# A change to a kernel

A Trainium2 kernel in Tile for eight cores. Each change is traced through the code before it is run; then its result is given, and at the end why.

## The inputs

From the reference program:

~~~python
D_MODEL = 1024
BATCH = 1
SEQ = 1024
DEPTH = 1
DEC_BATCH = 1
DEC_SEQ = 256
PAST_LEN = 128
ATTN_WIDTH = D_MODEL // 2
RWKV_WIDTH = D_MODEL - ATTN_WIDTH
ATTN_HEADS = 4
ATTN_QK_DIM = ATTN_WIDTH // (2 * ATTN_HEADS)
ATTN_V_DIM = 2 * ATTN_QK_DIM
RWKV_HEAD = 64
RWKV_HEADS = RWKV_WIDTH // RWKV_HEAD
DECAY_LORA = 32
AAA_LORA = 32
GATE_LORA = 96
ATTN_COLS = 3 * ATTN_WIDTH
RWKV_COLS = 3 * RWKV_WIDTH + 2 * DECAY_LORA + 2 * AAA_LORA + GATE_LORA
IN_COLS = ATTN_COLS + RWKV_COLS
RWKV_SPLITS = tuple(int(s) for s in np.cumsum([RWKV_WIDTH] * 3 + [DECAY_LORA] * 2 + [AAA_LORA] * 2 + [GATE_LORA])[:-1])
N_EXPERTS = 16
EXPERT_FF = 2 * D_MODEL
CAPACITY_FACTOR = 2
Q_BLOCK = 128
NORM_EPS = 1e-6
GN_EPS = 64e-5
kernel_name = 'hybrid_diffattn_rwkv7_ec_encoder'
_drawn_inputs = setup_float32
def setup_float32(seed: int = 0) -> dict:
    key = jax.random.key(0)
    ks = jax.random.split(key, 32)
    nrm = lambda i, shape, s: jax.random.normal(ks[i], shape, jnp.float32) * s
    L = DEPTH
    return {
        'x_prompt': nrm(0, (BATCH, SEQ, D_MODEL), 1.0),
        'x_sample': nrm(1, (DEC_BATCH, DEC_SEQ, D_MODEL), 1.0),
        'norm1_g': 1.0 + nrm(2, (L, D_MODEL), 0.02),
        'w_in': nrm(3, (L, D_MODEL, IN_COLS), D_MODEL ** -0.5),
        'lambda_qk': nrm(4, (L, 4, ATTN_QK_DIM), 0.1),
        'subln_g': 1.0 + nrm(5, (L, ATTN_V_DIM), 0.02),
        'shift_mu': jax.random.uniform(ks[6], (L, 2, RWKV_COLS), jnp.float32, 0.0, 0.5),
        'w0': jax.random.uniform(ks[7], (L, 2, RWKV_WIDTH), jnp.float32, -6.0, -0.5),
        'w2': nrm(8, (L, 2, DECAY_LORA, RWKV_WIDTH), 0.1 * DECAY_LORA ** -0.5),
        'a0': nrm(9, (L, 2, RWKV_WIDTH), 0.1),
        'a2': nrm(10, (L, 2, AAA_LORA, RWKV_WIDTH), 0.1 * AAA_LORA ** -0.5),
        'g2': nrm(11, (L, GATE_LORA, RWKV_WIDTH), GATE_LORA ** -0.5),
        'k_k': 0.85 + nrm(12, (L, RWKV_WIDTH), 0.02),
        'k_a': 1.0 + nrm(13, (L, RWKV_WIDTH), 0.02),
        'r_k': nrm(14, (L, RWKV_HEADS, RWKV_HEAD), 0.1),
        'lnx_w': 1.0 + nrm(15, (L, RWKV_WIDTH), 0.02),
        'lnx_b': nrm(16, (L, RWKV_WIDTH), 0.02),
        'w_out': nrm(17, (L, D_MODEL, D_MODEL), D_MODEL ** -0.5),
        'norm2_g': 1.0 + nrm(18, (L, D_MODEL), 0.02),
        'w_router': nrm(19, (L, D_MODEL, N_EXPERTS), D_MODEL ** -0.5),
        'w_gate': nrm(20, (L, N_EXPERTS, D_MODEL, EXPERT_FF), D_MODEL ** -0.5),
        'w_up': nrm(21, (L, N_EXPERTS, D_MODEL, EXPERT_FF), D_MODEL ** -0.5),
        'w_down': nrm(22, (L, N_EXPERTS, EXPERT_FF, D_MODEL), EXPERT_FF ** -0.5),
        'final_g': 1.0 + nrm(23, (D_MODEL,), 0.02),
    }
def setup_float32(seed=0):
    import zlib
    import numpy as np
    out = dict(_drawn_inputs(seed))
    spreads = {}
    factors = {'lambda_qk': 5.417,
     'subln_g': 3.793,
     'w2': 8.0,
     'a0': 3.12,
     'a2': 3.612,
     'k_k': 5.205,
     'k_a': 4.886,
     'lnx_w': 4.621,
     'lnx_b': 7.245,
     'norm2_g': 4.31,
     'final_g': 2.903}
    for name, (base, spread) in spreads.items():
        noise = np.random.default_rng([zlib.crc32(name.encode()), seed]).standard_normal(out[name].shape)
        drawn = base * np.exp(spread * noise) if base else spread * noise
        out[name] = __import__('jax').numpy.asarray(drawn.astype(out[name].dtype))
    for name, factor in factors.items():
        out[name] = (out[name] * factor).astype(out[name].dtype)
    return out
def setup_inputs():
    return {k: jnp.asarray(v).astype(jnp.bfloat16) for k, v in setup_float32(0).items()}
~~~

## The kernel

This version passes the check below. Parts that the changes do not touch are left out, as marked.

~~~python
import math
import concourse.bass as bass
from concourse import mybir
F32 = mybir.dt.float32
F16 = mybir.dt.float16
BF = mybir.dt.bfloat16
F32R = mybir.dt.float32r
A = mybir.AluOpType
AF = mybir.ActivationFunctionType
X = mybir.AxisListType.X
DBG = None
ALL = ("core_a", "core_b", "hbm")
def input_shard_spec():
    return {
        "w0": (None, None, ALL),
        "a0": (None, None, ALL),
        "w2": (None, None, None, ALL),
        "a2": (None, None, None, ALL),
        "g2": (None, None, ALL),
        "k_k": (None, ALL),
        "k_a": (None, ALL),
        "r_k": (None, ALL, None),
# ... lines 23 to 28 left out
NT = 1280
NCH = 20
K0 = math.exp(-0.5) * 0.5
def bc(ap, axis, n):
    a = ap.unsqueeze(axis)
    shp = list(a.shape)
    shp[axis] = n
    return a.broadcast_to(shp)
def kernel(tc, ins, outs):
    nc = tc.nc
    v, s, g, pe, sy = nc.vector, nc.scalar, nc.gpsimd, nc.tensor, nc.sync
    groups = [list(range(8))]
    pid = nc.partition_id()
    def dbg(name, ap):
        if DBG is not None:
            t = nc.dram_tensor("dbg_" + name, list(ap.shape), ap.dtype)
            nc.gpsimd.dma_start(t[tuple(slice(None) for _ in ap.shape)], ap)
            DBG.append("dbg_" + name)
# ... lines 47 to 50 left out
    NB = {"pe": 3, "pt": 3, "pa": 2}
    cyc = ["pe", "pt", "pa", "pe", "pt", "pa", "pe", "pt"]
    cnt = [0]
    def ps(tag=None):
        if tag is None:
            tag = cyc[cnt[0] % 8]
            cnt[0] += 1
        return psp.tile([128, 512], F32, name=tag, tag=tag, bufs=NB[tag])
    ident32 = cp.tile([128, 128], F32, name="ident32")
# ... lines 60 to 62 left out
    ident16 = cp.tile([128, 128], F16, name="ident16")
    v.tensor_copy(ident16[:], ident32[:])
    i64 = cp.tile([128, 64], F32, name="i64")
    v.tensor_tensor(i64[:], ident32[:, 0:64], ident32[:, 64:128], op=A.add)
    ii16 = cp.tile([128, 2, 64], F16, name="ii16")
    v.tensor_copy(ii16[:], bc(i64[:], 1, 2))
    ones_r = cp.tile([128, 128], F32R, name="ones_r")
    v.memset(ones_r[:].bitcast(F32), 1.0)
    ones32 = cp.tile([128, 128], F32, name="ones32")
    v.memset(ones32[:], 1.0)
    ones16 = cp.tile([128, 128], F16, name="ones16")
    v.memset(ones16[:], 1.0)
    mk = cp.tile([128, 128], F32, name="mk")
# ... lines 76 to 81 left out
    m0 = cp.tile([128, 8, 64], F32, name="m0")
    v.memset(m0[:], 1.0)
    v.memset(m0[:, :, 0:1], 0.0)
    neghalf = cp.tile([128, 16], F32, name="neghalf")
    v.memset(neghalf[:], -0.5)
    k0c = cp.tile([128, 1], F32, name="k0c")
    v.memset(k0c[:], K0)
    lnh = cp.tile([128, 1], F32, name="lnh")
    v.memset(lnh[:], -math.log(2.0))
    n1g = cp.tile([128, 8], BF, name="n1g")
    s.dma_start(n1g[:], ins["norm1_g"][0, :].rearrange("(k p) -> p k", p=128))
    n1f = cp.tile([128, 8], F32, name="n1f")
    v.tensor_copy(n1f[:], n1g[:])
    prm = cp.tile([128, 32], BF, name="prm")
    v.memset(prm[:], 0.0)
    PW0, PA0, PKK, PKA = 0, 1, 2, 3
    PMU = 4
    PRK = 20
    mu = ins["shift_mu"]
    muT = mu[0].rearrange("a c -> c a")
    lbd = cp.tile([128, 128], BF, name="lbd")
    v.memset(lbd[:], 0.0)
    g2t = cp.tile([128, 64], BF, name="g2t")
    lnw = cp.tile([128, 2, 64], BF, name="lnw")
    def param_loads():
        for h in range(2):
            s.dma_start(prm[64 * h:64 * h + 64, PMU:PMU + 2], muT[bass.ds(pid * 64 + 512 * h, 64), :])
        s.dma_start(prm[:, PMU + 4:PMU + 6], muT[1536:1664, :])
        s.dma_start(prm[0:64, PMU + 2:PMU + 4], muT[bass.ds(pid * 64 + 1024, 64), :])
        for d in range(2):
            s.dma_start(lbd[64 + 32 * d:96 + 32 * d, 64 * d:64 * d + 64], ins["a2"][0, d, :, :])
    def param_loads1():
        for (c, nm) in ((PW0, "w0"), (PA0, "a0")):
            sy.dma_start(prm[:, c:c + 1], ins[nm][0].rearrange("d c -> (d c)").unsqueeze(1))
        for (c, nm) in ((PKK, "k_k"), (PKA, "k_a")):
            for d in range(2):
                sy.dma_start(prm[64 * d:64 * d + 64, c:c + 1], ins[nm][0, :].unsqueeze(1))
        for d in range(2):
            sy.dma_start(lbd[32 * d:32 * d + 32, 64 * d:64 * d + 64], ins["w2"][0, d, :, :])
    def param_loads2():
        sy.dma_start(prm[0:96, PMU + 6:PMU + 8], muT[1664:1760, :])
        sy.dma_start(prm[0:64, PRK:PRK + 1], ins["r_k"][0, 0, :].unsqueeze(1))
        sy.dma_start(g2t[0:96, :], ins["g2"][0, :, :])
        sy.dma_start(lnw[:, 0, :], ins["lnx_w"][0:1, :].partition_broadcast(128))
        sy.dma_start(lnw[:, 1, :], ins["lnx_b"][0:1, :].partition_broadcast(128))
    sdp_ctx = tc.sbuf_pool(name="send", bufs=1)
    sdp = sdp_ctx.__enter__()
    snd = sdp.tile([128, 8, 192], F16, name="snd")
    snds = sdp.tile([128, 2, 192], F16, name="snds")
# ... lines 131 to 134 left out
    qa = mp.tile([128, NT], F16, name="qa")
    ka = mp.tile([128, 3, NT], F16, name="ka")
    bbd_ = [mp.tile([128, 8, 128], F32R, name="bbd"), mp.tile([128, 4, 128], F32R, name="bbd2")]
    kbd_ = [mp.tile([128, 8, 128], F32R, name="kbd"), mp.tile([128, 4, 128], F32R, name="kbd2")]
# ... lines 139 to 144 left out
    NW = 672
    C_RK, C_VQ, C_LO, C_XG, C_KA, C_VA = 0, 128, 256, 384, 480, 544
    wq = xp_.tile([128, 8, NW], BF, name="wq")
    xT = xp_.tile([128, 8, NT], F16, name="xT")
    win = ins["w_in"][0].rearrange("(k p) c -> p k c", p=128)
    param_loads()
    def ldw(dst, src, n):
        srcap = win[:, :, src:src + n] if isinstance(src, int) else win[:, :, bass.ds(src, n)]
        sy.dma_start(wq[:, :, dst:dst + n], srcap)
    xp, xs_ = ins["x_prompt"], ins["x_sample"]
    xn = []
    def ldx(t):
        xt = xp_.tile([128, 1024], BF, name="xn", bufs=6)
        sy.dma_start(xt[:], xp[0, 128 * t:128 * t + 128, :] if t < 8 else xs_[0, 128 * (t - 8):128 * (t - 8) + 128, :])
        xn.append(xt)
# ... lines 160 to 170 left out
    wr = cp.tile([128, 8, 16], BF, name="wr")
    sy.dma_start(wr[:], ins["w_router"][0].rearrange("(k p) f -> p k f", p=128))
    sgr = cp.tile([128, 1], BF, name="sgr")
    sy.dma_start(sgr[:], ins["subln_g"][0, :].unsqueeze(1))
    lq = cp.tile([128, 4, 64], BF, name="lq")
    sy.dma_start(lq[:], ins["lambda_qk"][0:1, :, :].partition_broadcast(128).rearrange("p a b c -> p (a b) c"))
    def zc(t):
        return t + 1 if t < 1024 else t + 3
    zrk = mp.tile([128, 1284], F16, name="zrk")
    zvq = mp.tile([128, 1284], F16, name="zvq")
    zlo = mp.tile([128, 1284], F16, name="zlo")
    zxg = mp.tile([128, 1284], F16, name="zxg")
# ... lines 183 to 185 left out
    va = mp.tile([128, 10, 130], F16, name="va")
    v.memset(va[:, :, 128:129], 1.0)
    dgs = []
    def warm(n, rhs, lhs=None, tag="pa"):
        p = ps(tag)
        for _ in range(n):
            pe.matmul(p[:], ones16[:] if lhs is None else lhs, rhs, start=True, stop=True)
    warm(4, xn[2][:, 0:512])
    warm(7, xn[3][:, 0:512])
    def stats(t):
        junk = xp_.tile([128, 1024], BF, name="junk", bufs=1)
        st = xp_.tile([128, 4], F32, name="st", bufs=4)
# ... lines 198 to 204 left out
        dg = xp_.tile([128, 128], F16, name="dg", bufs=6)
        v.tensor_scalar(dg[:], ident16[:], st[:, 2:3], None, op0=A.mult)
        dgs.append(dg)
    def transposes(si):
        t0, n = segs[si]
        for k in range(8):
            p = ps()
            for q in range(n // 128):
                t = t0 // 128 + q
                pe.matmul(p[:, 128 * q:128 * q + 128], xn[t][:, 128 * k:128 * k + 128], dgs[t][:], start=True, stop=True)
            if k % 2:
                v.tensor_scalar(xT[:, k, t0:t0 + n], p[:, 0:n], n1f[:, k:k + 1], None, op0=A.mult)
            else:
                s.activation(xT[:, k, t0:t0 + n], p[:, 0:n], AF.Copy, scale=n1f[:, k:k + 1])
    def proj(si, z, col, m, e, tag=None):
        t0, n = segs[si]
        p = ps(tag or ("pe" if e else "pt"))
        for k in range(8):
            pe.matmul(p[0:m, 0:n], wq[:, k, col:col + m], xT[:, k, t0:t0 + n], start=(k == 0), stop=(k == 7))
        if z is None:
            s.copy(ka[0:64, 0, t0:t0 + n], p[0:64, 0:n])
            for j in (1, 2):
                g.tensor_copy(ka[0:64, j, t0:t0 + n], ka[0:64, 0, t0:t0 + n])
        else:
            (s.copy if e else v.tensor_copy)(z[0:m, zc(t0):zc(t0) + n], p[0:m, 0:n])
    def inseg(si):
        t0, n = segs[si]
        for t in range(t0 // 128, (t0 + n) // 128):
            stats(t)
        transposes(si)
        proj(si, zlo, C_LO, 128, 0)
        proj(si, zrk, C_RK, 128, 1)
        proj(si, zvq, C_VQ, 128, 0)
    def inseg2(si):
        t0, n = segs[si]
        g.tensor_scalar(qa[0:64, t0:t0 + n], zvq[64:128, zc(t0):zc(t0) + n], 0.125, 0.0, op0=A.mult, op1=A.add)
        proj(si, None, C_KA, 64, 1, "pa")
        for t in range(t0 // 128, (t0 + n) // 128):
            p = ps("pa")
            for k in range(8):
                pe.matmul(p[:, 0:128], xT[:, k, 128 * t:128 * t + 128], wq[:, k, C_VA:C_VA + 128], start=(k == 0), stop=(k == 7))
            s.copy(va[:, t, 0:128], p[:, 0:128])
        proj(si, zxg, C_XG, 96, 1, "pa")
    prf = cp.tile([128, 32], F32, name="prf")
    w0h = cp.tile([128, 2], F32, name="w0h")
    ka2 = cp.tile([128, 2], F32, name="ka2")
    nkk = cp.tile([128, 1], F32, name="nkk")
    rk16 = cp.tile([128, 1], F16, name="rk16")
    coef = cp.tile([128, 4, 3], F32, name="coef")
    cen = cp.tile([128, 64], F32, name="cen")
    dvc = cp.tile([128, 3, 2, 64], F16, name="dvc")
    drk = cp.tile([128, 3, 128], F16, name="drk")
    dlo = cp.tile([128, 3, 128], F16, name="dlo")
    dxg = cp.tile([128, 3, 128], F16, name="dxg")
# ... lines 259 to 277 left out
    Ct = mp.tile([128, NCH, 4, 64], F16, name="Ct")
    GK = mp.tile([128, NCH, 2, 64], F16, name="GK")
    Vt = mp.tile([128, NCH, 64], F16, name="Vt")
    TX = mp.tile([128, NCH, 128], F16, name="TX")
    RP = mp.tile([128, NCH, 128], F16, name="RP")
    ST = mp.tile([128, NCH, 64], F16, name="ST")
    bon = mp.tile([128, 10], F32, name="bon")
    vraw = mp.tile([128, 10, 64], F16, name="vraw")
    g1t = mp.tile([128, 10, 64], F32, name="g1t")
    g2o = mp.tile([128, 10, 64], F32, name="g2o")
    def E(si):
        t0, n = segs[si]
        bbd, kbd = bbd_[si // 2], kbd_[si // 2]
        nch, nt, n0 = n // 64, n // 128, t0 // 64
        z0 = zc(t0)
        def shifted(p, dmat, z, k0, k1, m):
            for j, off in enumerate((0, -1, 1)):
                pe.matmul(p, dmat[k0:k1, j, 0:m], z[k0:k1, z0 + off:z0 + off + n], start=(j == 0), stop=(j == 2))
        pl = ps("pe")
        shifted(pl[:, 0:n], dlo, zlo, 0, 128, 128)
        l16 = wp.tile([128, 512], F16, name="l16")
# ... lines 299 to 303 left out
        tw = wp.tile([128, 8, 64], F32, name="tw")
        ta = wp.tile([128, 512], F32, name="ta")
# ... lines 306 to 308 left out
        tot = wp.tile([128, 8], F32, name="tot")
        v.tensor_reduce(tot[:, 0:nch], tw[:, 0:nch, :], axis=X, op=A.add)
        v.tensor_scalar(tot[:, 0:nch], tot[:, 0:nch], 64.0, None, op0=A.add)
        d1 = wp.tile([128, 8, 64], F32, name="d1")
# ... lines 313 to 315 left out
        P1 = wp.tile([128, 512], F32, name="P1")
        v.tensor_tensor_scan(P1[:, 0:n], m0[:, 0:nch, :].rearrange("p c t -> p (c t)"),
                             d1[:, 0:nch, :].rearrange("p c t -> p (c t)"), 0.0, op0=A.mult, op1=A.add)
        rf = wp.tile([128, 512], F32, name="rf")
        bf = wp.tile([128, 512], F32, name="bf")
        af = wp.tile([128, 512], F32, name="af")
# ... lines 322 to 325 left out
        et = wp.tile([128, 8], F32, name="et")
        s.activation(et[:, 0:nch], tot[:, 0:nch], AF.Exp, scale=-K0)
        AR = wp.tile([128, 8, 3, 64], F32R, name="AR", bufs=2)
# ... lines 329 to 331 left out
        k2 = wp.tile([128, 512], F32, name="k2")
        s.copy(k2[:, 0:n], pk[:, 0:n])
        sq = wp.tile([64, 512], F32R, name="sq")
# ... lines 335 to 338 left out
        nk = wp.tile([128, 8], F32, name="nk")
        v.tensor_scalar(nk[:, 0:nt], pss[:, 0:2 * nt].rearrange("p (t two) -> p t two", two=2)[:, :, 0], 1e-24, None, op0=A.max)
        g.tensor_tensor(nk[:, 4:4 + nt], nk[:, 0:nt], neghalf[:, 0:nt], op=A.pow)
        dk = wp.tile([128, 4, 128], F32R, name="dk")
# ... lines 343 to 347 left out
        kk = wp.tile([128, 512], F32, name="kk")
        v.scalar_tensor_tensor(out=kk[:, 0:n], in0=k2[:, 0:n], scalar=nkk[:, 0:1], in1=prb[:, 0:n],
                               op0=A.mult, op1=A.mult)
        kd = wp.tile([128, 512], F32, name="kd")
        v.tensor_scalar(kd[:, 0:n], ta[:, 0:n], ka2[:, 0:1], ka2[:, 1:2], op0=A.mult, op1=A.add)
        g.tensor_tensor(kd[:, 0:n], kd[:, 0:n], k2[:, 0:n], op=A.mult)
        bn = wp.tile([128, 512], F32, name="bn")
        v.scalar_tensor_tensor(out=bn[:, 0:n], in0=ta[:, 0:n], scalar=1.0, in1=kk[:, 0:n], op0=A.add, op1=A.mult)
        def c3(ap):
            return ap.rearrange("p (c t) -> p c t", t=64)
# ... lines 358 to 362 left out
        a16 = wp.tile([128, 8, 64], F16, name="a16", bufs=2)
        s.copy(a16[:, 0:nch, :], AR[:, 0:nch, 0, :].bitcast(F32))
        pr = ps("pe")
        shifted(pr[:, 0:n], drk, zrk, 0, 64, 128)
        v.tensor_tensor(AR[:, 0:nch, 1, :], c3(pr[:, 0:n]), c3(rf[:, 0:n]), op=A.mult)
        rkp = wp.tile([64, 512], F16, name="rkp")
# ... lines 369 to 380 left out
        for hs in range(2):
# ... lines 382 to 385 left out
    def Tg(si, st):
# ... lines 387 to 389 left out
        nch, nt, n0 = n // 64, n // 128, t0 // 64
# ... lines 391 to 408 left out
        Pj = wp.tile([128, 8, 64], F16, name="Pj", bufs=4)
        W = wp.tile([128, 8, 128], F16, name="W", bufs=4)
        Q = (slice(0, 64), slice(64, 128))
# ... lines 412 to 418 left out
        for lev in range(1, 6):
            Pn = wp.tile([128, 8, 64], F16, name="Pj", bufs=4)
            Wn = wp.tile([128, 8, 128], F16, name="W", bufs=4)
# ... lines 422 to 439 left out
        RT = wp.tile([128, 8, 64], F16, name="RT", bufs=2)
# ... lines 441 to 447 left out
        XA = wp.tile([128, 8, 128], F16, name="XA", bufs=2)
# ... lines 449 to 469 left out
    def run(*gens, lead=0):
        gens = list(gens)
        for _ in range(lead):
            next(gens[0])
        while gens:
            for g_ in list(gens):
                if next(g_, 0) == 0:
                    gens.remove(g_)
# ... lines 478 to 491 left out
    def gates():
        for (t0, n) in segs:
            p = ps("pe")
            for j, off in enumerate((0, -1, 1)):
                pe.matmul(p[0:96, 0:n], dxg[0:96, j, 0:96], zxg[0:96, zc(t0) + off:zc(t0) + off + n], start=(j == 0), stop=(j == 2))
            s.activation(sgf[:, t0:t0 + n], p[0:96, 0:n], AF.Tanh, scale=0.5)
            v.tensor_scalar(sgf[:, t0:t0 + n], sgf[:, t0:t0 + n], 0.5, 0.5, op0=A.mult, op1=A.add)
    def pre(q0, q1):
        nq = q1 - q0
        pg = ps("pe")
        for q in range(q0, q1):
            pe.matmul(pg[:, 64 * (q - q0):64 * (q - q0) + 64], sgf[0:96, 128 * q:128 * q + 128], g2t[0:96, :], start=True, stop=True)
        pgv = pg[:, 0:64 * nq].rearrange("p (q i) -> p q i", i=64)
        g1 = g1t[:, q0:q1, :]
        g2_ = g2o[:, q0:q1, :]
        v.tensor_tensor(g1, pgv, bc(lnw[:, 0, :], 1, nq), op=A.mult)
        g.tensor_tensor(g2_, vraw[:, q0:q1, :], bc(bon[:, q0:q1], 2, 64), op=A.mult)
        g.tensor_tensor(g2_, g2_, bc(lnw[:, 1, :], 1, nq), op=A.add)
        v.tensor_tensor(g2_, g2_, pgv, op=A.mult)
    def epi(q0, q1):
        nq = q1 - q0
        py = ps("pt")
# ... lines 514 to 520 left out
        y = wp.tile([128, 8, 64], F32, name="y", tag="sq")
        sm = wp.tile([128, 4, 8], F32, name="sm", bufs=2)
# ... lines 523 to 533 left out
    sgf = mp.tile([96, NT], F16, name="sgf")
    bd16 = cp.tile([128, 128], F16, name="bd16")
    def att_setup():
        nonlocal sg8, ls
        stb = cp.tile([128, 8], F32, name="stb")
        for c in range(8):
            g.memset(stb[:, c:c + 1], 2.0 ** (-2.0 * (c // 2 + 1)))
        slope = cp.tile([128, 1], F32, name="slope")
        v.tensor_copy(slope[:], stb[:, bass.ds(pid, 1)])
        nslope = cp.tile([128, 1], F32, name="nslope")
        v.tensor_scalar(nslope[:], slope[:], -1.0, None, op0=A.mult)
        sg8 = cp.tile([128, 1], F32, name="sg8")
        v.tensor_scalar(sg8[:], sgr[:], 0.8, None, op0=A.mult)
        lp = cp.tile([128, 2, 64], F32, name="lp")
        lqv = lq[:].rearrange("p (a b) c -> p a b c", b=2)
        v.tensor_tensor(lp[:], lqv[:, :, 0, :], lqv[:, :, 1, :], op=A.mult)
        ls = cp.tile([128, 4], F32, name="ls")
# ... lines 551 to 554 left out
        pos = wp.tile([128, NT], F16, name="pos", tag="pt")
        g.iota(pos[64:96, 0:1024], pattern=[[1, 1024]], base=0, channel_multiplier=0, allow_small_or_imprecise_dtypes=True)
        g.iota(pos[64:96, 1024:1280], pattern=[[1, 256]], base=0, channel_multiplier=0, allow_small_or_imprecise_dtypes=True)
        oh = cp.tile([128, 3], F32, name="oh")
# ... lines 559 to 562 left out
        cf = cp.tile([128, 8], F32, name="cf")
# ... lines 564 to 573 left out
        bd = cp.tile([128, 128], F32, name="bd")
# ... lines 575 to 577 left out
    def att1(q0, nq):
        T0, T = 128 * q0, 128 * nq
        mm = wp.tile([128, 8, 2], F32, name="mm", bufs=2)
# ... lines 581 to 597 left out
        nm = wp.tile([128, 8], F16, name="nm")
        mx = mm[:, 0:nq, 0]
        if nh == 2:
            mxt = wp.tile([128, 8], F32, name="mxt")
# ... lines 602 to 604 left out
        for hf in range(nh):
# ... lines 606 to 610 left out
    def att2(q0, nq, dstt):
        T0, T = 128 * q0, 128 * nq
        nh = (T + 511) // 512
        for hf in range(nh):
            a0, a1 = 512 * hf, min(T, 512 * hf + 512)
            n = a1 - a0
            pt = wp.tile([128, 8, 512], F16, name="pt", bufs=1)
# ... lines 618 to 631 left out
            for q in range(n // 128):
# ... lines 633 to 635 left out
                rc = wp.tile([128, 1], F32, name="rc")
# ... lines 637 to 651 left out
    wo = wap.tile([128, 8, 1024], BF, name="wo")
    sy.dma_start(wo[:], ins["w_out"][0].rearrange("(k p) f -> p k f", p=128))
    NA, NB_ = 4, 5
    def wsrc(i):
        e, r = divmod(i, 12)
        if r < 8:
            c = r // 2
            src = ins["w_up" if r % 2 else "w_gate"][0, e, :, 512 * c:512 * c + 512]
            return src.rearrange("(k p) f -> p k f", p=128)
        c = r - 8
        return ins["w_down"][0, e, 512 * c:512 * c + 512, :].rearrange("(k p) f -> p k f", p=128)
    wt = [None] * 24
    def wload(i, gate=None):
        pool, n = (wap, NA) if i % (NA + NB_) < NA else (wbp[0], NB_)
        w = pool.tile([128, 8, 512], BF, name="wch", bufs=n)
        if gate is not None:
            g.tensor_copy(w[:, 0, 0:1], gate)
        src = wsrc(i)
        dst = w[:] if i % 12 < 8 else w[:].rearrange("p k f -> p (k f)").rearrange("p (k f) -> p k f", k=4)
        sy.dma_start(dst, src)
        wt[i] = w
# ... lines 673 to 696 left out
    x2 = op_.tile([128, 1024], F32, name="x2")
    x2s = op_.tile([32, 1024], F32, name="x2s")
    gfr = op_.tile([128, 1024], BF, name="gfr")
# ... lines 700 to 703 left out
    ep = ectx.__enter__()
    HG = ep.tile([128, 8, 1024], F16, name="HG", tag="YP")
    HS = ep.tile([128, 2, 1024], F16, name="HS", tag="YS")
    AFg = ep.tile([128, 8, 2], F32, name="AFg")
    AFs = ep.tile([128, 2, 2], F32, name="AFs")
    rctx = tc.sbuf_pool(name="rt", bufs=2, reuse_waits="tile", side="right")
    rp = rctx.__enter__()
    octx2 = tc.sbuf_pool(name="own2", bufs=2, reuse_waits="tile")
    ow = octx2.__enter__()
    AT = ow.tile([128, 8, 192], F16, name="AT", bufs=1)
    ATs = ow.tile([32, 8, 192], F16, name="ATs", bufs=1)
    g2r = ow.tile([128, 1024], BF, name="g2r", bufs=1)
    sy.dma_start(g2r[:], ins["norm2_g"][0:1, :].partition_broadcast(128))
    xo = ow.tile([128, 1024], BF, name="xo", bufs=1)
    sy.dma_start(xo[:], xp[0, bass.ds(pid * 128, 128), :])
    xos = ow.tile([32, 1024], BF, name="xos", bufs=1)
    for j in range(2):
        sy.dma_start(xos[16 * j:16 * j + 16, :], xs_[0, bass.ds(pid * 16 + 128 * j, 16), :])
    ccx = tc.collective(replica_groups=groups, shared_outs=[ATs[:], AT[:], AFg[:], AFs[:], HS[:], HG[:]], sems=6)
    cc = ccx.__enter__()
    if True:
        i1 = cc.remote_dma_broadcast_einops(AT[:], snd[:], remote_sem=cc.sems[1], rearrange="R p S f -> S p R f")
        i0 = cc.remote_dma_broadcast_einops(ATs[:], snds[:], remote_sem=cc.sems[0], rearrange="R (S p) j f -> S (j p) R f", sizes={"j": 2, "p": 16})
        cc.wait_inc(cc.sems[1], i1, acquire=[AT[:]])
        cc.wait_inc(cc.sems[0], i0, acquire=[ATs[:]])
    catT = ow.tile([128, 8, 160], F16, name="catT", bufs=1)
    h2T = ow.tile([128, 8, 160], F16, name="h2T", bufs=1)
    h2 = ow.tile([128, 1024], F16, name="h2", bufs=1)
    h2s = ow.tile([32, 1024], F16, name="h2s", bufs=1)
    aff = ow.tile([128, 16], F32, name="aff", bufs=1)
    affs = ow.tile([32, 16], F32, name="affs", bufs=1)
# ... lines 735 to 737 left out
    def owner(np_, at, x_own, x2_, h2_, aff_, c0):
        P = slice(0, np_)
        atv = at[:].rearrange("p (h m) f -> p h m f", m=2)
        o = ow.tile([128, 4, 128], F16, name="o")
# ... lines 742 to 744 left out
        osq = ow.tile([128, 4, 128], F32, name="osq")
        s.activation(osq[P], o[P], AF.Square)
        oss = ow.tile([128, 8], F32, name="oss")
# ... lines 748 to 751 left out
        od = ow.tile([128, 4, 128], F16, name="od")
# ... lines 753 to 764 left out
        st2 = ow.tile([128, 8], F32, name="st2")
        xsq = ow.tile([128, 1024], BF, name="xsq")
        for hf in range(2):
# ... lines 768 to 776 left out
        for hf in range(2):
# ... lines 778 to 788 left out
        ex = ow.tile([128, 16], F32, name="ex")
        s.activation(ex[P], p[P, 0:16], AF.Exp, bias=st2[P, 4:5], accum_out=st2[P, 5:6])
        v.reciprocal(st2[P, 6:7], st2[P, 5:6])
        v.tensor_scalar(aff_[:], ex[P], st2[P, 6:7], None, op0=A.mult)
    def catr(at, P, k):
        rw = rwc[id(at)]
        return rw[P, 128 * k:128 * k + 128]
    rwc = {}
    for (at, np_) in ((AT, 128), (ATs, 32)):
        rw = ow.tile([128, 512], F16, name="rw")
        g.tensor_copy(rw[0:np_].rearrange("p (h f) -> p h f", h=8), at[:, :, 128:192])
        rwc[id(at)] = rw
    go = [owner(128, AT, xo, x2, h2, aff, 0), owner(32, ATs, xos, x2s, h2s, affs, 128)]
    for _ in range(3):
        for g_ in go:
            next(g_)
    for _ in go[0]:
        pass
    i1 = cc.remote_dma_broadcast_einops(AFg[:], aff[:].rearrange("p (s e) -> p s e", e=2), remote_sem=cc.sems[2], rearrange="R p S e -> S p R e")
    i3 = cc.remote_dma_broadcast_einops(HG[:], h2[:], remote_sem=cc.sems[5], repeat="R p f -> S p R f")
    cc.wait_inc(cc.sems[2], i1, acquire=[AFg[:]])
    rows = {}
    slot = ep.tile([128, 2], F32, name="slot")
    g.iota(slot[:, 0:1], pattern=[[0, 1]], base=0, channel_multiplier=1, allow_small_or_imprecise_dtypes=True)
    for b in range(4):
        g.iota(slot[32 * b:32 * b + 32, 1:2], pattern=[[0, 1]], base=0, channel_multiplier=1, allow_small_or_imprecise_dtypes=True)
    PTt, PTs = [], []
    P01 = ep.tile([128, 8, 2, 128], F16, name="P01")
    P01s = ep.tile([128, 2, 2, 32], F16, name="P01s")
    gcol = ep.tile([128, 8], F32, name="gcol")
    v.memset(gcol[:], 0.0)
    def routing(e, parts=(0, 1)):
        for (nt, AFt, ncol, M, dstP, nsl) in [((8, AFg, 1024, 128, P01, 128), (2, AFs, 256, 128, P01s, 32))[i_] for i_ in parts]:
            row = rp.tile([128, ncol], F32, name="row%d" % nt, bufs=1)
            for q0 in range(0, nt, 4):
                p = ps("pe")
                for q in range(q0, min(nt, q0 + 4)):
                    dg = rp.tile([128, 128], F32, name="dgr", bufs=4)
                    if q % 2:
                        s.activation(dg[:], ident32[:], AF.Copy, scale=AFt[:, q, e:e + 1])
                    else:
                        v.tensor_scalar(dg[:], ident32[:], AFt[:, q, e:e + 1], None, op0=A.mult)
                    pe.matmul(p[:, 128 * (q - q0):128 * (q - q0) + 128], ones32[:], dg[:], start=True, stop=True)
                w = 128 * (min(nt, q0 + 4) - q0)
                s.copy(row[:, 128 * q0:128 * q0 + w], p[:, 0:w])
            cm = rp.tile([128, 8, 128], F32, name="cm", bufs=1)
            for q in range(nt):
                g.affine_select(out=cm[:, q, :], in_=AFt[:, q, e:e + 1].broadcast_to([128, 128]), compare_op=A.is_gt, fill=-1.0,
                                base=0, pattern=[[1, 128]], channel_multiplier=-1)
            eq = rp.tile([128, 8, 128], F16, name="eq", bufs=1)
            v.tensor_tensor(eq[:, 0:nt, :], row[:, 0:ncol].rearrange("p (q t) -> p q t", t=128), cm[:, 0:nt, :], op=A.is_equal)
            prow = [ps("pe") for _ in range((ncol + 511) // 512)]
            for q in range(nt):
                C = rp.tile([128, 1024], F16, name="C", bufs=3)
                col = AFt[:, q, e:e + 1]
                lo, hi = 128 * q, 128 * q + 128
                v.tensor_scalar(C[:, 0:hi], row[:, 0:hi], col, None, op0=A.is_lt)
                if hi < ncol:
                    v.tensor_scalar(C[:, hi:ncol], row[:, hi:ncol], col, None, op0=A.is_le)
                for i, pr in enumerate(prow):
                    w = min(512, ncol - 512 * i)
                    pe.matmul(pr[:, 0:w], ones16[:], C[:, 512 * i:512 * i + w], start=(q == 0), stop=False)
            for i, pr in enumerate(prow):
                w = min(512, ncol - 512 * i)
                pe.matmul(pr[:, 0:w], ones16[:], eq[:, 4 * i:4 * i + w // 128, :].rearrange("p q t -> p (q t)"), start=False, stop=True)
            PT = ep.tile([128, ncol], F16, name="PT%d_%d" % (e, nt))
            sc = slot[:, 0:1] if nt == 8 else slot[:, 1:2]
            for i, pr in enumerate(prow):
                w = min(512, ncol - 512 * i)
                v.tensor_scalar(PT[:, 512 * i:512 * i + w], pr[:, 0:w], sc, None, op0=A.is_equal)
            rows[e, nt] = row
            (PTt if nt == 8 else PTs).append(PT)
            for q0 in range(0, nt, 4):
                p = ps("pe")
                w = min(4, nt - q0)
                for q in range(w):
                    pe.matmul(p[:, nsl * q:nsl * q + nsl], PT[0:nsl, 128 * (q0 + q):128 * (q0 + q) + 128], ident16[0:nsl, 0:nsl], start=True, stop=True)
                s.copy(dstP[:, q0:q0 + w, e, :], p[:, 0:nsl * w].rearrange("p (q s) -> p q s", s=nsl))
    for _ in go[1]:
        pass
    routing(0, (0,))
    i0 = cc.remote_dma_broadcast_einops(AFs[:], affs[:].rearrange("p (s e) -> p s e", e=2), remote_sem=cc.sems[3], rearrange="R (j p) S e -> S (R p) j e", sizes={"j": 2, "p": 16})
    i2 = cc.remote_dma_broadcast_einops(HS[:], h2s[:], remote_sem=cc.sems[4], repeat="R (j p) f -> S (R p) j f", sizes={"j": 2, "p": 16})
    cc.wait_inc(cc.sems[3], i0, acquire=[AFs[:]])
    cc.wait_inc(cc.sems[5], i3, acquire=[HG[:]])
    cc.wait_inc(cc.sems[4], i2, acquire=[HS[:]])
    ccx.__exit__(None, None, None)
    dbg("x2", x2[:])
    dbg("x2s", x2s[:])
# ... lines 878 to 881 left out
    xe = np2.tile([128, 8, 2, 160], F16, name="xe")
    act = [np2.tile([128, 16, 160], BF, name="act%d" % e) for e in range(2)]
    ye = [np2.tile([128, 1024], BF, name="ye%d" % e) for e in range(2)]
    yes = [np2.tile([128, 1024], BF, name="yes%d" % e) for e in range(2)]
    def gating(e):
        for (nt, PTl, ncol) in ((8, PTt, 1024), (2, PTs, 256)):
            gc = gcol[:, 4 * (nt == 2) + 2 * e:4 * (nt == 2) + 2 * e + 1]
            jk = rp.tile([128, 1024], F16, name="jk", bufs=1)
            v.scalar_tensor_tensor(out=jk[:, 0:ncol], in0=PTl[e][:], scalar=1.0, in1=rows[e, nt][:, 0:ncol], op0=A.mult, op1=A.mult, accum_out=gc)
    def dispatch(e):
        for k in range(8):
            p = ps("pt")
            for q in range(8):
                pe.matmul(p[:, 0:128], HG[:, q, 128 * k:128 * k + 128], P01[:, q, e, :], start=(q == 0), stop=(q == 7))
            for q in range(2):
                pe.matmul(p[:, 128:160], HS[:, q, 128 * k:128 * k + 128], P01s[:, q, e, :], start=(q == 0), stop=(q == 1))
            (v.tensor_copy if k % 2 else s.copy)(xe[:, k, e, :], p[:, 0:160])
    nxt = [NA + NB_]
    def refill():
        if nxt[0] < 24:
            wload(nxt[0])
            nxt[0] += 1
    def gateup(e):
        for c in range(4):
            wg, wu = wt[12 * e + 2 * c], wt[12 * e + 2 * c + 1]
            for f in range(4):
                pg_, pu_ = ps("pt"), ps("pa")
                for k in range(8):
                    pe.matmul(pg_[:, 0:160], wg[:, k, 128 * f:128 * f + 128], xe[:, k, e, :], start=(k == 0), stop=(k == 7))
                for k in range(8):
                    pe.matmul(pu_[:, 0:160], wu[:, k, 128 * f:128 * f + 128], xe[:, k, e, :], start=(k == 0), stop=(k == 7))
                sl = np2.tile([128, 160], F32, name="sl", bufs=3)
                s.activation(sl[:], pg_[:, 0:160], AF.Silu)
                v.tensor_tensor(act[e][:, 4 * c + f, :], sl[:], pu_[:, 0:160], op=A.mult)
            refill()
            refill()
    def down(e, hf):
        hs = slice(512 * hf, 512 * hf + 512)
        pd, pds = ps("pt"), ps("pa")
        for c in range(4):
            wd = wt[12 * e + 8 + c][:].rearrange("p k f -> p (k f)").rearrange("p (f d) -> p f d", f=4)
            for f in range(4):
                pe.matmul(pd[:], act[e][:, 4 * c + f, 0:128], wd[:, f, hs], start=(c + f == 0), stop=(c == 3 and f == 3))
            for f in range(4):
                pe.matmul(pds[32 * f:32 * f + 32, :], act[e][:, 4 * c + f, 128:160], wd[:, f, hs], start=(c == 0), stop=(c == 3), tile_position=(0, 32 * f))
        v.tensor_scalar(ye[e][:, hs], pd[:], gcol[:, 2 * e:2 * e + 1], None, op0=A.mult)
        s.activation(yes[e][:, hs], pds[:], AF.Copy, scale=gcol[:, 4 + 2 * e:5 + 2 * e])
    routing(0, (1,))
    dispatch(0)
# ... lines 931 to 934 left out
    down(0, 0)
    down(0, 1)
    for _ in range(4):
        refill()
    dispatch(1)
    rctx.__exit__(None, None, None)
    fctx = tc.sbuf_pool(name="fin", bufs=1, reuse_waits="tile")
    fp = fctx.__enter__()
    gateup(1)
    for _ in range(4):
        refill()
    YR = [fp.tile([128, 8, 512], BF, name="YR%d" % h) for h in range(2)]
    YRs = [fp.tile([128, 2, 512], BF, name="YRs%d" % h) for h in range(2)]
    YPt = wap.tile([128, 2, 8, 512], BF, name="YPt", tag="wo")
    YSt = fp.tile([128, 2, 2, 512], BF, name="YSt")
    FG = ep.tile([128, 8, 1024], BF, name="FG", tag="YP")
    FS = ep.tile([128, 2, 1024], BF, name="FS", tag="YS")
    ccx = tc.collective(replica_groups=groups, shared_outs=[YRs[0][:], YR[0][:], YRs[1][:], YR[1][:], FS[:], FG[:]], sems=6)
    cc = ccx.__enter__()
    YP = [YPt[:, h] for h in range(2)]
    YS = [YSt[:, h] for h in range(2)]
    sel0 = fp.tile([128, 16], F32, name="sel0")
    v.tensor_reduce(sel0[:], ident32[:].rearrange("p (r q) -> p q r", q=16), axis=X, op=A.add)
    esel = fp.tile([128, 2, 32], BF, name="esel")
    v.memset(esel[:], 0.0)
    v.tensor_copy(esel[:, 0, 0:16], sel0[:])
    v.tensor_copy(esel[:, 1, 16:32], sel0[:])
    idb = fp.tile([128, 128], BF, name="idb")
    v.tensor_copy(idb[:], ident32[:])
    fx = fp.tile([128, 1024], F32, name="fx")
    fxs = fp.tile([32, 1024], F32, name="fxs")
    fq = fp.tile([128, 512], BF, name="fq")
    f2 = fp.tile([128, 4], F32, name="f2")
    f2s = fp.tile([128, 4], F32, name="f2s")
    for hf in range(2):
        hs = slice(512 * hf, 512 * hf + 512)
        down(1, hf)
        n = 0
        for (nt, PTx, y_, dst) in ((8, PTt, ye, YP[hf]), (2, PTs, yes, YS[hf])):
            for q in range(nt):
                p = ps()
                for e in range(2):
                    pe.matmul(p[:], PTx[e][:, 128 * q:128 * q + 128], y_[e][:, hs], start=(e == 0), stop=(e == 1))
                (s.copy if n % 2 else v.tensor_copy)(dst[:, q, :], p[:])
                n += 1
        if True:
            i1 = cc.remote_dma_broadcast_einops(YR[hf][:], YP[hf], remote_sem=cc.sems[2 * hf + 1], rearrange="R p S f -> S p R f")
            i0 = cc.remote_dma_broadcast_einops(YRs[hf][:], YS[hf], remote_sem=cc.sems[2 * hf], rearrange="R (S p) j f -> S (R p) j f", sizes={"p": 16})
            cc.wait_inc(cc.sems[2 * hf + 1], i1, acquire=[YR[hf][:]])
            cc.wait_inc(cc.sems[2 * hf], i0, acquire=[YRs[hf][:]])
    for hf in range(2):
        hs = slice(512 * hf, 512 * hf + 512)
        for (np_, yr, x2_, fx_, f2_) in ((128, YR[hf], x2, fx, f2), (32, YRs[hf], x2s, fxs, f2s)):
            P = slice(0, np_)
            p = ps()
            if np_ == 32:
                for j in range(2):
                    pe.matmul(p[P, :], esel[:, j, :], yr[:, j, :], start=(j == 0), stop=(j == 1))
            else:
                for r in range(8):
                    pe.matmul(p[P, :], idb[:], yr[:, r, :], start=(r == 0), stop=(r == 7))
            v.tensor_tensor(fx_[P, hs], p[P, :], x2_[:, hs], op=A.add)
            s.activation(fq[P], fx_[P, hs], AF.Square, accum_out=f2_[P, hf:hf + 1])
    fo = fp.tile([128, 1024], BF, name="fo")
    fos = fp.tile([32, 1024], BF, name="fos")
    for (np_, fx_, f2_, fo_) in ((128, fx, f2, fo), (32, fxs, f2s, fos)):
        P = slice(0, np_)
        v.tensor_tensor(f2_[P, 0:1], f2_[P, 0:1], f2_[P, 1:2], op=A.add)
        v.tensor_scalar(f2_[P, 1:2], f2_[P, 0:1], 1.0 / 1024, 1e-6, op0=A.mult, op1=A.add)
        g.tensor_tensor(f2_[P, 2:3], f2_[P, 1:2], neghalf[P, 0:1], op=A.pow)
        v.scalar_tensor_tensor(out=fo_[:], in0=fx_[P], scalar=f2_[P, 2:3], in1=gfr[P, :], op0=A.mult, op1=A.mult)
    if True:
        i0 = cc.remote_dma_broadcast_einops(FS[:], fos[:], remote_sem=cc.sems[4], repeat="R (j p) f -> S (R p) j f", sizes={"j": 2, "p": 16})
        i1 = cc.remote_dma_broadcast_einops(FG[:], fo[:], remote_sem=cc.sems[5], repeat="R p f -> S p R f")
        cc.wait_inc(cc.sems[4], i0, acquire=[FS[:]])
        cc.wait_inc(cc.sems[5], i1, acquire=[FG[:]])
    ccx.__exit__(None, None, None)
    s.dma_start(outs[1][0].rearrange("(j p) f -> p j f", p=128), FS[:])
    sy.dma_start(outs[0][0].rearrange("(r p) f -> p r f", p=128), FG[:])
# ... lines 1014 to 1016 left out
~~~

## The check

Each version is built for the chip and then run in the instruction-level simulator with its race detector on. The run must end, and the outputs must be finite and agree with the reference within bounds. A version can fail by a data race, a semaphore race, a deadlock, NaN or inf, wrong values, a read of memory that it has not written, or a refusal by the build. The simulator fills memory that was never written with NaN and refuses most reads of bytes that still belong to an earlier tile. Tile gives a tile its slot at its first write; tiles of one tag take their slots in the order in which the code first writes them, while other ready work may be reordered; a deadlock over slots is found when the kernel is built.

## Change 1, to the kernel above

~~~diff
--- before.py
+++ after.py
@@ -1,5 +1,6 @@
 import math
 import concourse.bass as bass
+from concourse.libnrt import PhysicalAddress, get_dma_mask_from_physical, logical_to_physical_core_id
 from concourse import mybir
 F32 = mybir.dt.float32
 F16 = mybir.dt.float16
@@ -807,14 +808,16 @@
     i1 = cc.remote_dma_broadcast_einops(AFg[:], aff[:].rearrange("p (s e) -> p s e", e=2), remote_sem=cc.sems[2], rearrange="R p S e -> S p R e")
     i3 = cc.remote_dma_broadcast_einops(HG[:], h2[:], remote_sem=cc.sems[5], repeat="R p f -> S p R f")
     cc.wait_inc(cc.sems[2], i1, acquire=[AFg[:]])
-    rows = {}
-    slot = ep.tile([128, 2], F32, name="slot")
-    g.iota(slot[:, 0:1], pattern=[[0, 1]], base=0, channel_multiplier=1, allow_small_or_imprecise_dtypes=True)
-    for b in range(4):
-        g.iota(slot[32 * b:32 * b + 32, 1:2], pattern=[[0, 1]], base=0, channel_multiplier=1, allow_small_or_imprecise_dtypes=True)
+    io = ep.tile([128, 128], F16, name="io")
+    g.iota(io[:], pattern=[[1, 128]], base=0, channel_multiplier=0, allow_small_or_imprecise_dtypes=True)
+    ios = ep.tile([128, 128], F16, name="ios")
+    g.iota(ios[:], pattern=[[0, 4], [1, 32]], base=0, channel_multiplier=0, allow_small_or_imprecise_dtypes=True)
+    kc = ep.tile([128, 8], F16, name="kc")
+    g.iota(kc[:], pattern=[[-128, 8]], base=896, channel_multiplier=0, allow_small_or_imprecise_dtypes=True)
+    AH = ep.tile([128, 10, 2, 2], F16, name="AH")
     PTt, PTs = [], []
     P01 = ep.tile([128, 8, 2, 128], F16, name="P01")
-    P01s = ep.tile([128, 2, 2, 32], F16, name="P01s")
+    P01s = ep.tile([128, 2, 2, 128], F16, name="P01s")
     gcol = ep.tile([128, 8], F32, name="gcol")
     v.memset(gcol[:], 0.0)
     def routing(e, parts=(0, 1)):
@@ -835,35 +838,33 @@
             for q in range(nt):
                 g.affine_select(out=cm[:, q, :], in_=AFt[:, q, e:e + 1].broadcast_to([128, 128]), compare_op=A.is_gt, fill=-1.0,
                                 base=0, pattern=[[1, 128]], channel_multiplier=-1)
-            eq = rp.tile([128, 8, 128], F16, name="eq", bufs=1)
-            v.tensor_tensor(eq[:, 0:nt, :], row[:, 0:ncol].rearrange("p (q t) -> p q t", t=128), cm[:, 0:nt, :], op=A.is_equal)
-            prow = [ps("pe") for _ in range((ncol + 511) // 512)]
+            prk = ps("pe")
+            pe.matmul(prk[:, 0:nt], ident16[:], kc[:, 8 - nt:8], start=True, stop=False)
+            rs = rp.tile([128, 8], F32, name="rs%d" % nt, bufs=2)
+            v.memset(rs[:, nt - 1:nt], 0.0)
             for q in range(nt):
                 C = rp.tile([128, 1024], F16, name="C", bufs=3)
                 col = AFt[:, q, e:e + 1]
                 lo, hi = 128 * q, 128 * q + 128
-                v.tensor_scalar(C[:, 0:hi], row[:, 0:hi], col, None, op0=A.is_lt)
+                v.tensor_scalar(C[:, lo:hi], row[:, lo:hi], col, None, op0=A.is_lt)
                 if hi < ncol:
                     v.tensor_scalar(C[:, hi:ncol], row[:, hi:ncol], col, None, op0=A.is_le)
-                for i, pr in enumerate(prow):
-                    w = min(512, ncol - 512 * i)
-                    pe.matmul(pr[:, 0:w], ones16[:], C[:, 512 * i:512 * i + w], start=(q == 0), stop=False)
-            for i, pr in enumerate(prow):
-                w = min(512, ncol - 512 * i)
-                pe.matmul(pr[:, 0:w], ones16[:], eq[:, 4 * i:4 * i + w // 128, :].rearrange("p q t -> p (q t)"), start=False, stop=True)
-            PT = ep.tile([128, ncol], F16, name="PT%d_%d" % (e, nt))
-            sc = slot[:, 0:1] if nt == 8 else slot[:, 1:2]
-            for i, pr in enumerate(prow):
-                w = min(512, ncol - 512 * i)
-                v.tensor_scalar(PT[:, 512 * i:512 * i + w], pr[:, 0:w], sc, None, op0=A.is_equal)
-            rows[e, nt] = row
-            (PTt if nt == 8 else PTs).append(PT)
-            for q0 in range(0, nt, 4):
-                p = ps("pe")
-                w = min(4, nt - q0)
-                for q in range(w):
-                    pe.matmul(p[:, nsl * q:nsl * q + nsl], PT[0:nsl, 128 * (q0 + q):128 * (q0 + q) + 128], ident16[0:nsl, 0:nsl], start=True, stop=True)
-                s.copy(dstP[:, q0:q0 + w, e, :], p[:, 0:nsl * w].rearrange("p (q s) -> p q s", s=nsl))
+                    cj = rp.tile([128, 1024], F16, name="cj", bufs=1)
+                    s.activation(cj[:, hi:ncol], C[:, hi:ncol], AF.Copy, accum_out=rs[:, q:q + 1])
+                for j in range(q, nt):
+                    pe.matmul(prk[:, j:j + 1], C[:, 128 * j:128 * j + 128], ones16[:, 0:1], start=False, stop=False)
+            eq = rp.tile([128, 8, 128], F16, name="eq", bufs=1)
+            v.tensor_tensor(eq[:, 0:nt, :], row[:, 0:ncol].rearrange("p (q t) -> p q t", t=128), cm[:, 0:nt, :], op=A.is_equal)
+            for j in range(nt):
+                pe.matmul(prk[:, j:j + 1], eq[:, j, :], ones16[:, 0:1], start=False, stop=(j == nt - 1))
+            rk = rp.tile([128, 8], F32, name="rk%d" % nt, bufs=2)
+            v.tensor_tensor(rk[:, 0:nt], prk[:, 0:nt], rs[:, 0:nt], op=A.subtract)
+            for q in range(nt):
+                v.tensor_scalar(dstP[:, q, e, :], (io if nt == 8 else ios)[:], rk[:, q:q + 1], None, op0=A.is_equal)
+            g.tensor_copy(AH[:, q_off(nt):q_off(nt) + nt, e, 0], AFt[:, :, e])
+            g.tensor_tensor(AH[:, q_off(nt):q_off(nt) + nt, e, 1], AFt[:, :, e], AH[:, q_off(nt):q_off(nt) + nt, e, 0], op=A.subtract)
+    def q_off(nt):
+        return 0 if nt == 8 else 8
     for _ in go[1]:
         pass
     routing(0, (0,))
@@ -884,17 +885,28 @@
     ye = [np2.tile([128, 1024], BF, name="ye%d" % e) for e in range(2)]
     yes = [np2.tile([128, 1024], BF, name="yes%d" % e) for e in range(2)]
     def gating(e):
-        for (nt, PTl, ncol) in ((8, PTt, 1024), (2, PTs, 256)):
-            gc = gcol[:, 4 * (nt == 2) + 2 * e:4 * (nt == 2) + 2 * e + 1]
-            jk = rp.tile([128, 1024], F16, name="jk", bufs=1)
-            v.scalar_tensor_tensor(out=jk[:, 0:ncol], in0=PTl[e][:], scalar=1.0, in1=rows[e, nt][:, 0:ncol], op0=A.mult, op1=A.mult, accum_out=gc)
+        for (nt, Pt, c) in ((8, P01, 2 * e), (2, P01s, 4 + 2 * e)):
+            p = ps("pe")
+            for q in range(nt):
+                pe.matmul(p[:, 0:2], Pt[:, q, e, :], AH[:, q_off(nt) + q, e, :], start=(q == 0), stop=(q == nt - 1))
+            v.tensor_reduce(gcol[:, c:c + 1], p[:, 0:2], axis=X, op=A.add)
+    def mkPT(e):
+        for (nt, Pt, lst) in ((8, P01, PTt), (2, P01s, PTs)):
+            PT = ep.tile([128, 128 * nt], F16, name="PT%d_%d" % (e, nt))
+            for q0 in range(0, nt, 4):
+                p = ps("pe")
+                w = min(4, nt - q0)
+                for q in range(w):
+                    pe.matmul(p[:, 128 * q:128 * q + 128], Pt[:, q0 + q, e, :], ident16[:], start=True, stop=True)
+                s.copy(PT[:, 128 * q0:128 * (q0 + w)], p[:, 0:128 * w])
+            lst.append(PT)
     def dispatch(e):
         for k in range(8):
             p = ps("pt")
             for q in range(8):
                 pe.matmul(p[:, 0:128], HG[:, q, 128 * k:128 * k + 128], P01[:, q, e, :], start=(q == 0), stop=(q == 7))
             for q in range(2):
-                pe.matmul(p[:, 128:160], HS[:, q, 128 * k:128 * k + 128], P01s[:, q, e, :], start=(q == 0), stop=(q == 1))
+                pe.matmul(p[:, 128:160], HS[:, q, 128 * k:128 * k + 128], P01s[:, q, e, 0:32], start=(q == 0), stop=(q == 1))
             (v.tensor_copy if k % 2 else s.copy)(xe[:, k, e, :], p[:, 0:160])
     nxt = [NA + NB_]
     def refill():
@@ -932,11 +944,13 @@
     routing(1)
     gating(1)
     gateup(0)
+    mkPT(0)
     down(0, 0)
     down(0, 1)
     for _ in range(4):
         refill()
     dispatch(1)
+    mkPT(1)
     rctx.__exit__(None, None, None)
     fctx = tc.sbuf_pool(name="fin", bufs=1, reuse_waits="tile")
     fp = fctx.__enter__()
@@ -947,9 +961,12 @@
     YRs = [fp.tile([128, 2, 512], BF, name="YRs%d" % h) for h in range(2)]
     YPt = wap.tile([128, 2, 8, 512], BF, name="YPt", tag="wo")
     YSt = fp.tile([128, 2, 2, 512], BF, name="YSt")
-    FG = ep.tile([128, 8, 1024], BF, name="FG", tag="YP")
+    FGt = ep.tile([128, 2, 8, 512], BF, name="FG", tag="YP")
+    FG = [FGt[:, h] for h in range(2)]
     FS = ep.tile([128, 2, 1024], BF, name="FS", tag="YS")
-    ccx = tc.collective(replica_groups=groups, shared_outs=[YRs[0][:], YR[0][:], YRs[1][:], YR[1][:], FS[:], FG[:]], sems=6)
+    g.memset(FGt[:].rearrange("p h r f -> p (h r f)").bitcast(F32), 0.0)
+    g.memset(FS[:].rearrange("p r f -> p (r f)").bitcast(F32), 0.0)
+    ccx = tc.collective(replica_groups=groups, shared_outs=[YRs[0][:], YR[0][:], YRs[1][:], YR[1][:], FS[:], FGt[:]], sems=7)
     cc = ccx.__enter__()
     YP = [YPt[:, h] for h in range(2)]
     YS = [YSt[:, h] for h in range(2)]
@@ -995,21 +1012,35 @@
                     pe.matmul(p[P, :], idb[:], yr[:, r, :], start=(r == 0), stop=(r == 7))
             v.tensor_tensor(fx_[P, hs], p[P, :], x2_[:, hs], op=A.add)
             s.activation(fq[P], fx_[P, hs], AF.Square, accum_out=f2_[P, hf:hf + 1])
-    fo = fp.tile([128, 1024], BF, name="fo")
+    foh = [fp.tile([128, 512], BF, name="fo%d" % h) for h in range(2)]
     fos = fp.tile([32, 1024], BF, name="fos")
-    for (np_, fx_, f2_, fo_) in ((128, fx, f2, fo), (32, fxs, f2s, fos)):
+    for (np_, fx_, f2_, fo_) in ((128, fx, f2, foh), (32, fxs, f2s, [fos[:, 0:512], fos[:, 512:1024]])):
         P = slice(0, np_)
         v.tensor_tensor(f2_[P, 0:1], f2_[P, 0:1], f2_[P, 1:2], op=A.add)
         v.tensor_scalar(f2_[P, 1:2], f2_[P, 0:1], 1.0 / 1024, 1e-6, op0=A.mult, op1=A.add)
         g.tensor_tensor(f2_[P, 2:3], f2_[P, 1:2], neghalf[P, 0:1], op=A.pow)
-        v.scalar_tensor_tensor(out=fo_[:], in0=fx_[P], scalar=f2_[P, 2:3], in1=gfr[P, :], op0=A.mult, op1=A.mult)
-    if True:
-        i0 = cc.remote_dma_broadcast_einops(FS[:], fos[:], remote_sem=cc.sems[4], repeat="R (j p) f -> S (R p) j f", sizes={"j": 2, "p": 16})
-        i1 = cc.remote_dma_broadcast_einops(FG[:], fo[:], remote_sem=cc.sems[5], repeat="R p f -> S p R f")
-        cc.wait_inc(cc.sems[4], i0, acquire=[FS[:]])
-        cc.wait_inc(cc.sems[5], i1, acquire=[FG[:]])
+        for hf in range(2):
+            hs = slice(512 * hf, 512 * hf + 512)
+            v.scalar_tensor_tensor(out=fo_[hf][:] if np_ == 128 else fo_[hf], in0=fx_[P, hs], scalar=f2_[P, 2:3], in1=gfr[P, hs], op0=A.mult, op1=A.mult)
+    for arm in tc.SwitchCoreId([mybir.EngineType.Pool]):
+        me = arm.logical % 8
+        first = arm.logical - me
+        phys = [logical_to_physical_core_id(first + r, arm.node_id_4, trn_type="TRN2") for r in range(8)]
+        masks = [get_dma_mask_from_physical(q, phys[0]) for q in phys]
+        to = PhysicalAddress.from_phys(phys[0], node_id=arm.node_id_4)
+        for h in range(2):
+            cc.remote_dma(FGt[:, h, me, :], foh[h][:], remote_sem=cc.sems[5 + h], pid=to.pnc, routing_id=to.rid, dma_engine_mask=masks[me])
+        for j in range(2):
+            cc.remote_dma(FS[16 * me:16 * me + 16, j, :], fos[16 * j:16 * j + 16, :], remote_sem=cc.sems[4], pid=to.pnc,
+                          routing_id=to.rid, dma_engine_mask=masks[me])
+        if me == 0:
+            n = sum(bin(m).count("1") for m in masks)
+            for h in range(2):
+                cc.wait_inc(cc.sems[5 + h], n, acquire=[FG[h]])
+            cc.wait_inc(cc.sems[4], 2 * n, acquire=[FS[:]])
     ccx.__exit__(None, None, None)
+    for h in range(2):
+        sy.dma_start(outs[0][0].rearrange("(r p) f -> p r f", p=128)[:, :, 512 * h:512 * h + 512], FG[h])
     s.dma_start(outs[1][0].rearrange("(j p) f -> p j f", p=128), FS[:])
-    sy.dma_start(outs[0][0].rearrange("(r p) f -> p r f", p=128), FG[:])
     for c in (fctx, nctx, ectx, bctx, octx, sdp_ctx, actx, pspool, cpool):
         c.__exit__(None, None, None)
~~~

### Trace

1. The hunks in order.
- Import: three names from `concourse.libnrt`.
- Constants: `rows` and `slot` go. `io`, `ios`, `kc` and `AH` come into `ep`, and `P01s` widens from 32 to 128 slots.
- `routing`: the two-bank `prow` becomes one bank `prk` (tag "pe"). New `rp` tiles are `cj`, `rs8/rs2` and `rk8/rk2`. `dstP` is written by a compare.
- `gating`: matmuls into a "pe" bank, then a reduce to `gcol`. New `mkPT` writes `PT` tiles. `dispatch` slices `P01s` to 0:32.
- Call sites: `mkPT(0)` after `gateup(0)`, `mkPT(1)` after `dispatch(1)`.
- Final tiles: `FGt` [128,2,8,512], two memsets, `sems=7`.
- Tail: `foh` halves, a `SwitchCoreId` block with `remote_dma` to core 0, waits only for `me == 0`, and output DMAs by half.

2. Is the rank formula right? For block q, `C[:, lo:hi]` holds row[t] < a_s, and `C[:, hi:ncol]` holds row[t] <= a_s. Matmuls over j >= q add to column j, at partition t, the count of s in block q that beat t.
- q=0, nt=8: columns 0..7 are updated and `rs[:,0]` sums columns 128:1024.
- q=3: lo=384, columns 3..7 are updated, `rs[:,3]` sums 512:1024.
- q=7: column 7 only, and no `rs` write.

For token t in block j, later tokens that beat it number 128(7-j) minus those with a_s <= a_t, which is `rs[:,j]`. `kc` column j is 896-128j, exactly 128(7-j). For nt=2 the slice `kc[:, 6:8]` is 128, 0. Ties inside a block come from `eq`, which marks p < t through the affine select. The count in `rk = prk - rs` is the full rank, tie rule included.

3. Are bytes of `C` read that are no longer written? Columns 0:lo are now unwritten. The matmuls start at 128j with j >= q, and the copy reads hi:ncol. Every read begins at lo or later, so the smaller write suffices.

4. Is `rs` fully written before the subtract? Columns 0..nt-2 come from `accum_out=rs[:, q:q + 1]`, and column nt-1 from `v.memset(rs[:, nt - 1:nt], 0.0)`. The subtract reads 0:nt only. The sum is kept in F32 and at most 896; `cj` is F16 but holds only 0 or 1. The ScalarE page says the accumulator sums along the free dimension. Retained code writes `accum_out=f2_[P, hf:hf + 1]` into a fresh column, so the result is stored rather than added to old SBUF bytes.

5. Does the single bank `prk` keep its sums? The first matmul, `prk[:, 0:nt]` with start=True, sets the written bits of all nt columns. Everything after is start=False. The Trainium skill's PSUM page says such writes add where the bit is set and that a start clears the whole bank; no second start lands in this bank, because another `ps("pe")` tile is another bank. Columns 0..nt-2 never get stop=True, only the bank's last matmul does, on column nt-1; that page states the last flag has no observable effect on hardware. The read is one PSUM operand and one SBUF operand on VectorE, which is legal.

6. Do the one-hot matrices keep their meaning? `io` is 0..127 along the free axis, and `P01[:, q, e, s]` is 1 when the rank equals s. `ios` repeats 0..31 four times (4·32=128 elements), so `P01s` repeats its 32 slots. That matches `pds[32 * f:32 * f + 32]`, whose four partial sums need four copies of each selector. The iota pattern has two levels while its output is flat; the element counts agree at 128. `dispatch` takes one copy, 0:32, and keeps its 160 columns.

7. Is the gate exact enough? `AH[...,0]` is the F16 affinity and `AH[...,1]` the remainder. The matmul picks both and `tensor_reduce` adds them in F32, giving about 22 bits. The columns `2 * e` and `4 + 2 * e` equal the old indices. `q_off` is defined after `routing` but before its first call. GpSimd touches only SBUF in both `AH` writes.

8. Does `mkPT` write before `PTx` is read? With lhsT `Pt[:, q0 + q, e, :]` (token by slot) and the identity as rhs, the output is slot by token. For nt=8, q0 is 0 then 4; for nt=2, w=2 and 256 columns are written. The lists receive e=0 then e=1, and the combine loop reads them after both calls.

9. Can slots lock up? `C` has three slots, each freed by its matmuls and copy. `cj` has one slot with no reader and frees after each activation. `prk` holds one of three "pe" banks where two were held before. `FGt` uses tag "YP": its first write is the memset, behind the last `HG` read in `dispatch(1)`, which is issued earlier and does not depend on it. No cycle appears. Space grows in `ep` by roughly 1.4 KiB (`P01s` +768, `io` and `ios` 512, small tiles). In `rp`, `cj` replaces `jk` at 2 KiB. The total cannot be formed.

10. Are the `FGt` memset shapes legal? 2·8·512 BF elements become 4096 F32 words, and `FS` 2048 become 1024. Cores other than 0 then read zeros instead of unwritten memory in the final DMAs. Does the check look at those zeros? Only core 0 gets a full `FG`. The printed lines do not say which core's output is compared; the deliberate zero fill is consistent with core 0 alone, but this is not closed by a line.

11. Do the remote writes cover core 0's tiles? Each core writes `FGt[:, h, me, :]`, eight disjoint blocks per half. `FS[16 * me:16 * me + 16, j, :]` from `fos[16 * j:16 * j + 16]` matches the old map (R p) j. Outputs of half h read [128,8,512], matching the sliced destination.

12. Do the counts match? Semaphores 5 and 6 each receive one DMA per core: n is the sum of mask bits over eight senders. Semaphore 4 receives two per core, hence `2 * n`. Indices 4..6 fit `sems=7`, and 0..3 stay with the YR transfers. Each wait takes the full sum, so a partial arrival cannot satisfy it. The Trainium skill does not say how `remote_dma` counts per mask bit; n is consistent with one increment per engine used.

13. Could a sender reach core 0 before its memset? The memsets precede `tc.collective(... FGt[:] ...)`, and `FGt` and `FS` are declared shared outputs there, as the retained `YR` tiles are. The output DMAs follow the acquires of `FG[h]` and `FS` on core 0. Elsewhere they follow only the memsets, and no remote write targets those cores.

14. Weighing. The rank arithmetic, PSUM grouping and selectors close by their own lines. The riskiest new access is the remote write into `FGt` on core 0, closed by `cc.wait_inc(cc.sems[5 + h], n, acquire=[FG[h]])`. Left open are the zeros on cores 1 to 7 and the builder's view of raw `remote_dma` inside a core switch. With no demonstrated fault, the forecast is a pass, with wrong values from the zero outputs as the main alternative.

Verdict before the run: it passes the check (chance of passing: 69 in 100).

### Result

The version passed the check.

## Why change 1 passed

A near version read memory that it had not written, or went out of bounds:

~~~text
concourse.bass_interp.WorkerFailure: Worker process crashed during simulation: 2 (exit code 1), 3 (exit code 1), 4 (exit code 1), 5 (exit code 1), 6 (exit code 1), 7 (exit code 1), 8 (exit code 1)
Worker 2 raised RuntimeError: Attempt to read data for sbuf tensor FS_4446 (id: 408) accessed memory that's potentially conflicting with
- HS_2910 (line 707, id: 248)
(The other workers' errors are in this exception's `raised`, and on stderr.)
~~~

From that version to this one (the hunks that bear on the fault; 9 others are left out):

~~~diff
--- before.py
+++ after.py
@@ -949,7 +962,10 @@
     YPt = wap.tile([128, 2, 8, 512], BF, name="YPt", tag="wo")
     YSt = fp.tile([128, 2, 2, 512], BF, name="YSt")
-    FG = ep.tile([128, 8, 1024], BF, name="FG", tag="YP")
+    FGt = ep.tile([128, 2, 8, 512], BF, name="FG", tag="YP")
+    FG = [FGt[:, h] for h in range(2)]
     FS = ep.tile([128, 2, 1024], BF, name="FS", tag="YS")
-    ccx = tc.collective(replica_groups=groups, shared_outs=[YRs[0][:], YR[0][:], YRs[1][:], YR[1][:], FS[:], FG[:]], sems=6)
+    g.memset(FGt[:].rearrange("p h r f -> p (h r f)").bitcast(F32), 0.0)
+    g.memset(FS[:].rearrange("p r f -> p (r f)").bitcast(F32), 0.0)
+    ccx = tc.collective(replica_groups=groups, shared_outs=[YRs[0][:], YR[0][:], YRs[1][:], YR[1][:], FS[:], FGt[:]], sems=7)
     cc = ccx.__enter__()
     YP = [YPt[:, h] for h in range(2)]
~~~

The place most likely to break is the output DMA on cores 1 to 7. The kernel before the change fills `FS` and `FG` on all cores, because `remote_dma_broadcast_einops` pushes to every receiver. Here each `cc.remote_dma` uses `pid=to.pnc` taken from `phys[0]`, so only core 0 receives bytes. Yet `s.dma_start(outs[1][0]..., FS[:])` and the two `FG[h]` DMAs stand outside the switch and run on all eight cores.

`FS` has tag "YS", the slot that `HS` used. The line that keeps it right is `g.memset(FS[:]...bitcast(F32), 0.0)`, with its partner for `FGt`, both ahead of `tc.collective`. Every core thereby writes these bytes under the new names before any read.

The near version has no memset. Its sends and output DMAs are not printed; its single `FG` tile and `sems=6` show that those of `FG` cannot be the same lines as here. Its message fits sends to core 0 alone: workers 2 to 8 failed, worker 1 is not in the list, and worker 2 read `FS_4446` over `HS_2910`. `FG` over `HG` (tag "YP") likely had the same fault; the message names only `FS`. The rule comes from the stated check and the message: most reads of bytes that still belong to an earlier tile are refused, and this one was. On cores 1 to 7 the zeros are harmless to this check, since the run passed.

On a chip. No chip run of this version is shown, and a pass in the simulator leaves that open.

The trace in hindsight. The forecast was right. Step 10 decided it: "Cores other than 0 then read zeros instead of unwritten memory" is the near version's fault and its cure. Step 14 then named the remote write into `FGt` as riskiest instead of these reads.

Step 13 is false in "Elsewhere they follow only the memsets": a dependent after the join waits for the largest announced count over the arms, and the join pads the arms that announce none, so those DMAs follow the join too.

The pass settles the doubt of step 10 about zeros on cores 1 to 7, and that of steps 12 and 14 about the count `n` and raw `remote_dma` in a switch, in the simulator. Step 12's count per mask bit was a guess.

To carry over. When a broadcast to all cores becomes a send to one core, check every read of the destination that the other cores still execute, and find the local write that gives those bytes to the new tile, above all where its tag reuses an earlier tile's slot.
